# A change to a kernel

A Trainium2 kernel in Tile. Each change is traced through the code before it is run; then its result is given, and at the end why.

## The inputs

From the reference program:

~~~python
D_MODEL = 1024
BATCH = 1
SEQ = 2048
DEPTH = 1
GLA_HEADS = 4
GLA_DK = 64
GLA_DV = 128
GLA_QK_WIDTH = GLA_HEADS * GLA_DK
GLA_WIDTH = GLA_HEADS * GLA_DV
GATE_RANK = 16
GATE_NORMALIZER = 16.0
CHUNK = 64
CONV_WIDTH = D_MODEL // 2
CONV_GROUPS = 8
CONV_K = 3
MIX_WIDTH = GLA_WIDTH + CONV_WIDTH
D_FF = int(math.ceil(8 * D_MODEL / 3 / 256) * 256)
NORM_EPS = 1e-6
COL_Q = GLA_QK_WIDTH
COL_K = GLA_QK_WIDTH
COL_V = GLA_WIDTH
COL_G = GLA_WIDTH
COL_A = GATE_RANK
COL_CB = CONV_WIDTH
COL_CC = CONV_WIDTH
COL_CH = CONV_WIDTH
IN_COLS = COL_Q + COL_K + COL_V + COL_G + COL_A + COL_CB + COL_CC + COL_CH
kernel_name = "hymba_gla_shortconv_block"
_drawn_inputs = setup_inputs
def setup_inputs(seed: int = 0) -> dict:
    key = jax.random.key(seed)
    ks = jax.random.split(key, 16)
    f32 = jnp.float32
    n = lambda k, shape, scale: (jax.random.normal(k, shape, f32) * scale)
    return {
        "x": n(ks[0], (BATCH, SEQ, D_MODEL), 1.0),
        "norm1_g": 1.0 + n(ks[1], (DEPTH, D_MODEL), 0.02),
        "w_in": n(ks[2], (DEPTH, D_MODEL, IN_COLS), D_MODEL ** -0.5),
        "w_gate_up": n(ks[3], (DEPTH, GATE_RANK, GLA_QK_WIDTH), GATE_RANK ** -0.5),
        "b_gate": n(ks[4], (DEPTH, GLA_QK_WIDTH), 0.01),
        "gla_norm_g": 1.0 + n(ks[5], (DEPTH, GLA_DV), 0.02),
        "conv_w": n(ks[6], (DEPTH, CONV_K, CONV_WIDTH), CONV_K ** -0.5),
        "w_out": n(ks[7], (DEPTH, MIX_WIDTH, D_MODEL), MIX_WIDTH ** -0.5),
        "norm2_g": 1.0 + n(ks[8], (DEPTH, D_MODEL), 0.02),
        "w_ffn_gate": n(ks[9], (DEPTH, D_MODEL, D_FF), D_MODEL ** -0.5),
        "w_ffn_up": n(ks[10], (DEPTH, D_MODEL, D_FF), D_MODEL ** -0.5),
        "w_ffn_down": n(ks[11], (DEPTH, D_FF, D_MODEL), D_FF ** -0.5),
        "norm_f_g": 1.0 + n(ks[12], (D_MODEL,), 0.02),
    }
def setup_inputs(seed=0):
    import zlib
    import numpy as np
    out = dict(_drawn_inputs(seed))
    spreads = {}
    factors = {'b_gate': 8.0, 'gla_norm_g': 6.834, 'norm2_g': 4.98, 'norm_f_g': 2.887}
    for name, (base, spread) in spreads.items():
        noise = np.random.default_rng([zlib.crc32(name.encode()), seed]).standard_normal(out[name].shape)
        drawn = base * np.exp(spread * noise) if base else spread * noise
        out[name] = __import__('jax').numpy.asarray(drawn.astype(out[name].dtype))
    for name, factor in factors.items():
        out[name] = (out[name] * factor).astype(out[name].dtype)
    return out
~~~

## The kernel

This version passes the check below. Parts that the changes do not touch are left out, as marked.

~~~python
from contextlib import ExitStack
from collections import deque
from itertools import chain
import concourse.bass as bass
import concourse.tile as tile
from concourse import mybir
from concourse._compat import with_exitstack
from concourse.masks import make_identity
F32 = mybir.dt.float32
F32R = mybir.dt.float32r
U32 = mybir.dt.uint32
AF = mybir.ActivationFunctionType
ALU = mybir.AluOpType
PSUM = bass.MemoryType.PSUM
DRAM = bass.MemoryType.DRAM
P = 128
D = 1024
SEQ = 2048
PB = 512
NB = SEQ // PB
KD = D // P
PT = PB // P
HEADS = 4
DFF = 2816
NF = DFF // P
GROUPS = (0, 2, 5, 8)
LAST_GROUP = GROUPS[-1]
EARLY = 7
EPS = 1e-6
PRODUCTS = [
    ("A11", "B11"), ("S1", "T1"), ("S2", "T2"), ("A12", "B21"),
    ("S3", "T3"), ("S4", "B22"), ("A22", "T4"),
]
LATER = ("B21", "T3", "B22", "T4")
WHOLE = ("T3", "B22", "T4")
C_G1, C_G2, C_GF, C_BG, C_GN, C_CW = 0, 8, 16, 24, 26, 27
N_SMALL = 39
@with_exitstack
def tile_hymba_block(ctx, tc, x, xt, win, wa, wgu, wout, wffn, wdown, wdown_first, small, out):
    nc = tc.nc
    act, dve, pool, pe = nc.scalar, nc.vector, nc.gpsimd, nc.tensor
    def pool_of(name, bufs, **kw):
        return ctx.enter_context(tc.tile_pool(name=name, bufs=bufs, **kw))
    const = pool_of("const", 1)
    opp = pool_of("opp", 28)
    rawp = pool_of("rawp", 2)
    wqp = pool_of("wqp", 4)
    tp = pool_of("tp", 9)
    tiny = pool_of("tiny", 2)
    ps = pool_of("ps", 8, space=PSUM)
    dram = pool_of("dram", 1, space=DRAM)
    mixing = ExitStack()
    mixer = mixing.enter_context(tc.tile_pool(name="mixer", bufs=1))
    mtiny = mixing.enter_context(tc.tile_pool(name="mtiny", bufs=2))
    bx = [mixing.enter_context(tc.tile_pool(name="bx", bufs=11)), None]
    ident = mixer.tile([P, P], F32, name="ident")
    make_identity(nc, ident)
    ones = const.tile([P, P], F32, name="ones")
    dve.memset(ones[:], 1.0)
    mask = mixer.tile([P, 2, P], F32, name="mask")
    dve.memset(mask[:], 1.0)
    pool.affine_select(
        out=mask[:], in_=mask[:], compare_op=ALU.is_ge, fill=0.0, base=0,
        pattern=[[0, 2], [1, P]], channel_multiplier=-1,
    )
    one_t = ones[:, 0:1]
    eps = const.tile([P, 1], F32, name="eps")
    dve.memset(eps[:], EPS)
    sml = const.tile([P, N_SMALL], F32, name="sml")
    nc.sync.dma_start(sml[:], small)
    wgu_sb = mixer.tile([64, 256], F32, name="wgu_sb")
    wa_sb = mixer.tile([P, 23 * 32], F32R, name="wa_sb")
    dve.memset(wa_sb[:].bitcast(F32), 0.0)
    scores = mixer.tile([P, HEADS, P], F32, name="scores")
    dve.memset(scores[:], 0.0)
    carry = mixer.tile([P, HEADS, P], F32, name="carry")
    dve.memset(carry[:], 0.0)
    state = [mixer.tile([P, P], F32, name=f"state{i}") for i in range(2)]
    halo = mixer.tile([P, 4, 2], F32, name="halo")
    dve.memset(halo[:], 0.0)
    def scratch(name, n):
        return [
            [dram.tile([P, PB], F32, name=f"{name}{b}_{i}") for i in range(n)] for b in range(NB)
        ]
    s_kq, s_d, s_v, s_g = scratch("sk", 4), scratch("sd", 2), scratch("sv", 4), scratch("sg", 4)
    s_x1 = scratch("sx", KD)
    s_mix = [[dram.tile([P, 2, PB], F32, name=f"sm{b}_{k}") for k in range(4)] for b in range(NB)]
    s_gla = [dram.tile([P, HEADS, 2, PB], F32, name=f"sgla{b}") for b in range(NB)]
    s_act = [
        [
            {
                n: dram.tile([P, 2, PB], F32, name=f"sa{half}_{m}_{n}")
                for n in ("B11", "B12", "B21", "B22", "T1", "T2", "T3", "T4")
            }
            for m in range(NF // 2)
        ]
        for half in range(2)
    ]
    s_h2 = {n: [dram.tile([P, PB], F32, name=f"sf{n}_{k}") for k in range(4)] for n in LATER}
    def made_ahead(name, whole):
        return dram.tile([P, PB] if whole else [P, 2, PB], F32, name=name)
    s_h2p = {
        n: [made_ahead(f"sh{n}_{k}", True) for k in range(4)] for _, n in PRODUCTS
    }
    s_h1 = {
        n: [made_ahead(f"si{n}_{k}", n in WHOLE) for k in range(4)] for _, n in PRODUCTS
    }
    def col(c):
        return sml[:, c : c + 1]
    def bank(name="mm"):
        return ps.tile([P, PB], F32, name=name, tag="mm")
    def tt(name):
        return tp.tile([P, PB], F32, name=name, tag="t")
    def bt(name, shape=(P, PB)):
        return bx[0].tile(list(shape), F32, name=name, tag="b")
    def load(dst, src):
        return nc.sync.dma_start(dst, src)
    def store(dst, src):
        return nc.sync.dma_start(dst, src)
    last_hi, raw_loads = [], []
    strict, queue = [], {}
    def placed(engine, make):
        with ExitStack() as stack:
            if strict and engine in queue:
                stack.enter_context(tc.issue_after(queue[engine].ins))
            i = make()
        if strict:
            queue[engine] = i
        return i
    def split(src, hi, lo, rest="dve"):
        last_hi[:] = [placed("act", lambda: act.activation(hi, src, AF.Copy))]
        minus = (dve if rest == "dve" else pool).tensor_tensor
        return placed(rest, lambda: minus(lo, src, hi.bitcast(F32), ALU.subtract))
    def rsqrt(y, v, l, y0):
        placed("act", lambda: act.activation(l, v, AF.Ln))
        placed("act", lambda: act.activation(y0, l, AF.Exp, scale=-0.5))
        newton(y, v, l, y0)
    def newton(y, v, l, y0):
        placed("dve", lambda: dve.tensor_tensor(l, y0, y0, ALU.mult))
        placed("dve", lambda: dve.scalar_tensor_tensor(l, l, -0.5, v, ALU.mult, ALU.mult))
        placed("dve", lambda: dve.scalar_tensor_tensor(y, l, 1.5, y0, ALU.add, ALU.mult))
    def column_rstd(ssq, n, rb=None):
        rb = ssq if rb is None else rb
        tot = bank("tot")
        pe.matmul(tot[:], ones[:], ssq[:], start=True, stop=True)
        finish_rstd(rb, tot, n)
        return rb
    def both_rstd(ssq, rb):
        tot = [bank("tot") for _ in range(2)]
        for j in range(2):
            pe.matmul(tot[j][:], ones[:], ssq[j][:], start=True, stop=True)
        l, y0 = [[bt(n) for _ in range(2)] for n in ("l", "y0")]
        with tc.issue_after(last_silu[0].ins):
            last_exp[:] = [act.preload_act_table_set("natural_log_exp_and_others")]
# ... lines 155 to 167 left out
    def finish_rstd(v, tot, n, rb=None):
        l, y0 = bt("l"), bt("y0")
        act.activation(l[:], tot[:], AF.Ln, bias=eps[:], scale=1.0 / n)
        act.activation(y0[:], l[:], AF.Exp, scale=-0.5)
        dve.tensor_scalar(v[:], tot[:], 1.0 / n, EPS, ALU.mult, ALU.add)
        newton((v if rb is None else rb)[:], v[:], l[:], y0[:])
    background = []
    pace, ahead, hurry = [0], [], []
    def step():
        while background:
            try:
                next(background[0])
                return
            except StopIteration:
                background.pop(0)
    def tick():
        pace[0] += 1
        if pace[0] % 2 == 0 or hurry:
            step()
        elif ahead and pace[0] % 4 == 1:
            next(ahead[0], None)
    def begun(work, n):
        for _ in range(n):
            next(work)
            yield
    def together(*works):
        works = list(works)
        while works:
            works = [w for w in works if next(w, works) is None]
            yield
    def unhurried():
        hurry.clear()
        yield
    def pause(n):
        for _ in range(n):
            yield
    def drain_background(until=lambda: False):
        while background and not until():
            step()
    def split_op(src):
        o = opp.tile([P, 2, PB], F32R, name="op", tag="op")
        split(src, o[:, 0, :], o[:, 1, :])
        return o
    def no_operands():
        return {b: [] for _, b in PRODUCTS}
    def combine(src, g, rb, put):
        order = [kj for k in range(4) for kj in ((k, 0), (k, 1), (k + 4, 1), (k + 4, 0))]
        ahead = deque()
        def fetch():
            if order:
                k, j = order.pop(0)
                h = bt("h")
                load(h[:], src(k, j))
                ahead.append((k, j, h))
        def quad():
            k, j, h = ahead.popleft()
            fetch()
            with tc.issue_after(last_plus[0].ins):
                scaled(col(g + k), rb[j], h)
            return h
        fetch()
        fetch()
        for k in range(4):
            b11 = quad()
            put("B11", k, b11)
            yield
            b12, t1 = quad(), bt("t1")
            pool.tensor_tensor(t1[:], b12[:], b11[:], ALU.subtract)
            put("T1", k, t1)
            yield
            b22 = quad()
            pool.tensor_tensor(t1[:], b22[:], t1[:], ALU.subtract)
            put("T2", k, t1)
            yield
            pool.tensor_tensor(b12[:], b22[:], b12[:], ALU.subtract)
            put("T3", k, b12)
            yield
            b21 = quad()
            put("B21", k, b21)
            yield
            pool.tensor_tensor(t1[:], b21[:], t1[:], ALU.subtract)
            put("T4", k, t1)
            yield
            put("B22", k, b22)
            yield
    def build_first(h, raw):
# ... lines 254 to 257 left out
        def turn(n, i, rest="dve"):
            w[n] = weight_quarter(raw[:, i, :], rest)
        def fill(n):
            for _ in range(n):
                q = w["A11"][:, 0, :]
                placed("pe", lambda: pe.matmul(warm[:], q[:, 0:P], q, start=True, stop=True))
# ... lines 264 to 272 left out
        def scale():
            k, j = next(scale_next, (None, None))
            if j is not None:
                placed("dve", lambda: scaled(col(C_G1 + k), rbs[j], h[k, j]))
# ... lines 277 to 281 left out
        for k, j in places:
# ... lines 283 to 285 left out
            x = opp.tile([P, 2, PB], F32R, name="op", tag="op")
# ... lines 287 to 308 left out
        def difference(n, ks, beside=False):
            for k in ks:
                yy, aa, bb = [h[k + dk, j][:] for dk, j in terms[n]]
                if beside:
                    pool.tensor_tensor(yy, aa, bb, ALU.subtract)
                else:
                    placed("dve", lambda: dve.tensor_tensor(yy, aa, bb, ALU.subtract))
        def parts(n, ks):
            for k in ks:
                dk, j = terms[n][0]
                ops[n].append(split_op(h[k + dk, j][:]))
        return ops, [(r, j, o[r, j], True) for j in range(2) for r in range(2)], difference, parts
    def plain_unit(src, ops):
        with tc.issue_after(last_load[0].ins):
            raw = raw_weights(src)
        us, columns = [], (("B11", "B21"), ("B12", "B22"))
        rows_of = (0, 1), (3, 2)
        w = {0: [weight_quarter(raw[:, i, :]) for i in rows_of[0]]}
        for r in range(2):
            for j in range(2):
                o = bank()
                if (r, j) == (0, 1):
                    w[1] = [weight_quarter(raw[:, i, :]) for i in rows_of[1]]
                for i, n in enumerate(columns[j]):
                    for k in range(4):
                        product_step(o, w[r][i], ops[n], k, i == 0)
                    tick()
                us.append((r, j, settled(o, True), False))
        return us
    beside = []
    def weight_quarter(src, rest="dve"):
        n = src.shape[-1]
        if n > PB // 2:
            beside.clear()
            h = wqp.tile([P, 2, PB], F32R, name="wq", tag="wq")[:, :, 0:n]
        elif beside:
            h = beside.pop()
        else:
            both = wqp.tile([P, 2, PB], F32R, name="wq", tag="wq")
            beside.append(both[:, :, PB // 2 : PB // 2 + n])
            h = both[:, :, 0:n]
        split(src, h[:, 0, :], h[:, 1, :], rest)
        return h
    def raw_weights(src):
        n = src.shape[-1]
        raw = rawp.tile([P, 4 * PB], F32, name="raw", tag="raw")[:, 0 : 4 * n]
        raw = raw.rearrange("p (a n) -> p a n", a=4)
        raw_loads.append(load(raw, src))
        return raw
    def unit_weights(w, src, raw=None):
        raw = raw_weights(src) if raw is None else raw
        n = src.shape[-1]
        a11, a12, a22, a21 = [raw[:, i, :] for i in range(4)]
        s1 = rawp.tile([P, PB], F32, name="s1", tag="s1", bufs=1)[:, 0:n]
        w["A11"] = weight_quarter(a11)
        pool.tensor_tensor(s1, a21, a22, ALU.add)
        pool.tensor_tensor(a21, a11, a21, ALU.subtract)
        pool.tensor_tensor(a11, s1, a11, ALU.subtract)
        w["S1"] = weight_quarter(s1)
        yield
        w["S2"] = weight_quarter(a11)
        w["A12"] = weight_quarter(a12)
        w["S3"] = weight_quarter(a21)
        pool.tensor_tensor(a12, a12, a11, ALU.subtract)
        w["S4"] = weight_quarter(a12)
        w["A22"] = weight_quarter(a22)
    def product_step(o, w, op, k, first, s=slice(0, PB)):
        n = len(op)
        c = slice(k * P, (k + 1) * P)
        wh, wl = w[:, 0, c], w[:, 1, c]
        xh, xl = op[k][:, 0, s], op[k][:, 1, s]
        pe.matmul(o[:, s], wh, xh, start=first and k == 0, stop=False, skip_group_check=True)
        pe.matmul(o[:, s], wh, xl, start=False, stop=False, skip_group_check=True)
        return pe.matmul(o[:, s], wl, xh, start=False, stop=k == n - 1, skip_group_check=True)
    begun_weights, last_plus = [], []
    def begin_weights(src):
        w = {}
        making = unit_weights(w, src)
        next(making)
        begun_weights.append((w, making))
    def unit(src, ops, into=None, raw=None, onto=None):
# ... lines 390 to 396 left out
        def mul(i, o=None):
            first = o is None
            o = bank() if first else o
            n, m = PRODUCTS[i]
            split_whole(late.pop(i, ()))
            for k in range(len(ops[m])):
                product_step(o, w[n], ops[m], k, first)
            tick()
            return o
        def copied(name, o, at):
            if onto is not None:
                return plus(onto[at], o)
            t = tt(name) if into is None else into[at]
            act.activation(t[:], o[:], AF.Copy)
            return t
        def plus(t, o):
            last_plus[:] = [dve.tensor_tensor(t[:], o[:], t[:], ALU.add)]
            return t
# ... lines 415 to 426 left out
        if into or onto:
            copied("c21", oa, (1, 0))
        return [(0, 0, c11, False), (1, 1, c22, False), (0, 1, c12, False), (1, 0, oa, True)]
    def settled(c, in_psum):
        if not in_psum:
            return c
        s = tt("c11")
        act.activation(s[:], c[:], AF.Copy)
        return s
    last_silu, last_exp, late = [], [], {}
    def silu(c, in_psum):
        s = tt("sg") if in_psum else c
        with ExitStack() as stack:
            if last_exp:
                stack.enter_context(tc.issue_after(last_exp[0].ins))
            last_silu[:] = [act.activation(s[:], c[:], AF.Silu)]
        return s
    def row_stats(b):
        ssq = mtiny.tile([P, PT, 2], F32, name="ssq", tag="ssq")
        def fetch(t):
            xs = [bt("xn") for _ in range(2)]
            for e, xn in enumerate(xs):
                r0 = b * PB + t * P
                load(xn[:], x[r0 : r0 + P, e * PB : (e + 1) * PB])
            return xs
        nxt = fetch(0)
        yield
        for t in range(PT):
# ... lines 455 to 457 left out
            for e, xn in enumerate(xs):
                with tc.issue_after(queue["act"].ins):
                    act.activation(xn[:], xn[:], AF.Square, accum_out=ssq[:, t, e : e + 1])
            yield
        dve.tensor_tensor(ssq[:, :, 0], ssq[:, :, 0], ssq[:, :, 1], ALU.add)
        mean_square(ssq)
        rbs[b] = rows_rstd(ssq)
    def mean_square(ssq):
        v = ssq[:, :, 0]
        placed("dve", lambda: dve.tensor_scalar(v, v, 1.0 / D, EPS, ALU.mult, ALU.add))
    def rows_rstd(ssq):
        v = ssq[:, :, 0]
        l, y0 = [mtiny.tile([P, PT], F32, name=n, tag=n) for n in ("rl", "ry")]
        rsqrt(v, v, l[:], y0[:])
        rep = bt("rep", (P, PT, P))
        all4 = v.rearrange("p (t c) -> p t c", c=1).to_broadcast([P, PT, P])
        placed("dve", lambda: dve.tensor_copy(rep[:], all4))
        rb_ps = bank("rb_ps")
        for t in range(PT):
            to = rb_ps[:, t * P : (t + 1) * P]
            placed("pe", lambda: pe.transpose(to, rep[:, t, :], ident[:]))
        return rb_ps
    rbs, raws, last_load, rows, squares = {}, {}, [], {}, {}
    def row_squares(b, t):
        placed("act", lambda: act.activation(
            rows[b, t], rows[b, t], AF.Square, accum_out=squares[b][:, t, 0:1]
        ))
    def first_loads():
        raw = rawp.tile([P, 4, PB], F32, name="raw", tag="raw")
        def load_rows(b, ts):
            if b not in squares:
                squares[b] = mtiny.tile([P, PT, 2], F32, name="ssq", tag="ssq")
            for t in ts:
                xr = opp.tile([P, 2 * PB], F32, name="xr", tag="op")
                rows[b, t] = xr[:]
                r0 = b * PB + t * P
                load(xr[:], x[r0 : r0 + P, :])
        def load_columns(b, ks):
            for k in ks:
                h = raws[k, b] = tt("h") if len(raws) < 6 else bt("h")
                last_load[:] = [load(h[:], xt[b, :, k, :])]
        load_rows(0, range(PT))
        for i in (0, 3, 1, 2):
            raw_loads.append(load(raw[:, i, :], win[0][:, i, :]))
        load_columns(0, range(4))
        for ts, ks in (((0, 1), (4, 5)), ((2,), (6,)), ((3,), (7,))):
            load_rows(1, ts)
            load_columns(0, ks)
        load_columns(1, range(KD))
        return raw
    def scaled(g, rb, h):
        return dve.scalar_tensor_tensor(h[:], h[:], g, rb[:], ALU.mult, ALU.mult)
    def gate_weights():
        raw = bt("wa", (P, KD, 32))
        load(raw[:], wa)
        top = wa_sb[:, 0 : 12 * 32].rearrange("p (k e c) -> p k e c", e=6, c=16)
        low = wa_sb[:, 12 * 32 : 20 * 32].rearrange("p (k e c) -> p k e c", e=4, c=16)
        r0, r1 = raw[:, 0:4, 0:16], raw[:, 4:8, 0:16]
        split(r0, top[:, :, 2, :], top[:, :, 3, :])
        split(r0, top[:, :, 4, :], top[:, :, 5, :])
        split(r1, low[:, :, 2, :], low[:, :, 3, :])
        strict.clear()
        yield
    def opening(difference, parts):
        for ks in ((0, 1), (2, 3)):
            difference("T1", ks)
            parts("T1", ks)
            yield
        difference("T3", range(4), True)
        for ks in ((0, 1), (2, 3)):
            difference("T2", ks)
            parts("T2", ks)
            yield
        begin_weights(win[2])
        difference("T4", range(4), True)
        yield
        for ks in ((0, 1), (2, 3)):
            parts("T3", ks)
            yield
        yield
        for k in range(4):
            parts("T4", (k,))
            yield
    def h1_ahead():
        def put(n, k, h):
            if n in WHOLE:
                store(s_h1[n][k][:], h[:])
                return
            hi, lo = [bx[0].tile([P, PB], F32R, name=e, tag="b") for e in ("hi", "lo")]
            split(h[:], hi[:], lo[:])
            for e, y in enumerate((hi, lo)):
                store(s_h1[n][k][:, e, :], y[:].bitcast(F32))
        yield from combine(lambda k, j: xt[2 + j, :, k, :], C_G1, (rbs[2], rbs[3]), put)
    def load_pairs(src):
        ops = no_operands()
        for _, n in PRODUCTS:
            ops[n] = [(load_whole if n in WHOLE else load_pair)(p) for p in src[n]]
        return ops
    def load_whole(src):
        o = opp.tile([P, 2, PB], F32R, name="op", tag="op")
        load(o[:, 1, :].bitcast(F32), src[:])
        split(o[:, 1, :].bitcast(F32), o[:, 0, :], o[:, 1, :])
        return o
    def load_pair(src):
        o = opp.tile([P, 2, PB], F32R, name="op", tag="op")
        load(o[:].bitcast(F32), src[:])
        return o
    def gate(half, ops):
        a = bank("a_ps")
        names = "B11", "T1", "B21", "B22"
        for n in names:
            for k in range(4):
                q = {"B11": 3 * k + 1, "T1": 3 * k, "B21": 2 * k + 13, "B22": 2 * k + 12}[n]
                w = wa_sb[:, 32 * q : 32 * q + P]
                for e in range(2):
                    pe.matmul(
                        a[:], w, ops[n][k][:, e, :], start=(n, k, e) == ("B11", 0, 0),
                        stop=n == "B22" and k == 3 and e == 1, skip_group_check=True,
                    )
        a_sb = bt("a_sb")
        act.activation(a_sb[:], a[:], AF.Copy)
        yield
        for j in range(2):
            small = decays[2 * half + j] = [
                mtiny.tile([P, 2, PT], F32, name=n, tag=n, bufs=4) for n in ("em", "dn", "el")
            ]
            for i in range(2):
                z, r = bank("z"), slice(32 * j, 32 * j + 32)
                pe.matmul(
                    z[:], wgu_sb[r, i * P : (i + 1) * P], a_sb[r, :], start=True, stop=True
                )
                forget_gate(2 * half + j, i, z, *small)
                yield
    def forget_gate(b, i, z, em, dn, el):
        bg = col(C_BG + i)
        t1, t2 = bt("g1"), bt("g2")
        act.activation(t1[:], z[:], AF.Abs, bias=bg)
        dve.tensor_scalar(t2[:], z[:], bg, 0.0, ALU.add, ALU.min)
        act.activation(t1[:], t1[:], AF.Exp, scale=-1.0)
        act.activation(t1[:], t1[:], AF.Ln, bias=one_t)
        dve.tensor_tensor(t2[:], t2[:], t1[:], ALU.subtract)
        for t in range(PT):
            s = slice(t * P, (t + 1) * P)
            dve.tensor_tensor_scan(t1[:, s], ones[:], t2[:, s], 0.0, ALU.mult, ALU.add)
        bs = t1.rearrange("p (a b) -> p a b", b=P)
        dd = t2.rearrange("p (a b) -> p a b", b=P)
        act.activation(em[:, i, :], bs[:, :, 63], AF.Exp, scale=1.0 / 16.0)
        dve.tensor_tensor(dd, bs, bs[:, :, 63:64].to_broadcast([P, PT, P]), ALU.subtract)
        act.activation(el[:, i, :], dd[:, :, P - 1], AF.Exp, scale=1.0 / 16.0)
        dve.tensor_tensor(dn[:, i, :], em[:, i, :], el[:, i, :], ALU.mult)
        store(s_d[b][i][:], t2[:])
    def in_proj(half, ops, first=None, raws=()):
        def units():
            for u in range(12) if half else (0, 1, 2, 3, 6, 7, 8, 4, 5, 9, 10, 11):
                if half or u > 1:
                    us = unit(win[u], ops, raw=raws[u] if u < len(raws) else None)
                else:
                    us = plain_unit(win[u], ops) if u else first
                if half == 0 and u == 1:
                    del ops["B12"]
                yield us
# ... lines 619 to 624 left out
        for i0 in (0, 2):
            if not half and i0:
                hurry.append(True)
                output_gate(half, units)
                hurry.clear()
            cc = {(r, j): settled(c, p) for r, j, c, p in next(units)}
            ch = {(r, j): c for r, j, c, _ in next(units)}
            for r in range(2):
                i = i0 + r
                left = halo[:, i, :]
                for j in range(2):
                    s = tp.tile([P, PB + 2], F32, name="u", tag="t")
# ... lines 637 to 647 left out
            for r, j, c, _ in next(units):
                y = cc[r, j]
                dve.tensor_tensor(y[:], c[:], y[:], ALU.mult)
                hi = tp.tile([P, PB], F32R, name="hi", tag="t")
                split(y[:], hi[:], y[:].bitcast(F32R))
                dst = s_mix[2 * half + j][i0 + r]
                store(dst[:, 0, :], hi[:].bitcast(F32))
                store(dst[:, 1, :], y[:])
    def output_gate(half, units):
        for i0 in (0, 2):
            for r, j, c, p in next(units):
                store(s_g[2 * half + j][i0 + r][:], silu(c, p)[:])
        background.append(gla_half(half))
# ... lines 661 to 683 left out
    def gla_load(b, t):
        s = slice(t * P, (t + 1) * P)
        kq, e, vt, g = [bt(n, (P, 4, P)) for n in ("kq", "ee", "vt", "gt")]
        for dst, src in ((kq, s_kq[b]), (e[:, 2:4, :], s_d[b]), (vt, s_v[b]), (g, s_g[b])):
            for i, r in enumerate(src):
                load(dst[:, i, :], r[:, s])
        act.activation(e[:, 0:2, :], e[:, 2:4, :], AF.Exp, scale=-1.0 / 16.0)
        act.activation(e[:, 2:4, :], e[:, 2:4, :], AF.Exp, scale=1.0 / 16.0)
# ... lines 692 to 696 left out
    def gla_scores(b, t, kq, kt, v, g):
        sc = [ps.tile([P, 2, P], F32, name="sc", tag="mm") for _ in range(2)]
        for i in range(2):
            for e in range(2):
                r = slice(64 * e, 64 * e + 64)
                pe.matmul(sc[e][:, i, :], kq[r, i, :], kq[r, 2 + i, :], start=True, stop=True)
        smv = scores.rearrange("p (i e) c -> p e i c", e=2)
        for e in range(2):
            dve.copy_predicated(smv[:, e], mask[:].bitcast(U32), sc[e][:])
        kt_ps = ps.tile([P, 2, P], F32, name="kt_ps", tag="mm")
        for i in range(2):
            pe.transpose(kt_ps[:, i, :], kq[:, i, :], ident[:])
        v_ps = ps.tile([P, HEADS, P], F32, name="v_ps", tag="mm")
        for h in range(HEADS):
            pe.transpose(v_ps[:, h, :], v[:, h, :], ident[:])
        act.activation(kt[:, 0:2, :], kt_ps[:], AF.Copy)
        act.activation(v[:], v_ps[:], AF.Copy)
        if b or t:
            em = decays[b][0]
            for h in range(HEADS):
                i, r = h // 2, slice(64 * (h % 2), 64 * (h % 2) + 64)
                act.activation(carry[r, h, :], state[i][r, :], AF.Copy, scale=em[r, i, t : t + 1])
        return kq, kt, v, g
    def gla_outputs(b, t, kq, kt, v, g):
        first = b == 0 and t == 0
        _, dn, el = decays[b]
        o = ps.tile([P, HEADS, P], F32, name="o_ps", tag="mm")
        for h in range(HEADS):
            pe.matmul(o[:, h, :], scores[:, h, :], v[:, h, :], start=True, stop=first)
            if not first:
                pe.matmul(o[:, h, :], kq[:, 2 + h // 2, :], carry[:, h, :], start=False, stop=True)
        if b < NB - 1 or t < PT - 1:
            kv = ps.tile([P, 2, P], F32, name="kv", tag="mm")
            for i in range(2):
                for e in range(2):
                    pe.matmul(
                        kv[64 * e : 64 * e + 64, i, :], kt[:, i, 64 * e : 64 * e + 64],
                        v[:, 2 * i + e, :], start=True, stop=True,
                    )
            for i in range(2):
                last = el[:, i, t : t + 1]
                if first:
                    dve.tensor_scalar(state[i][:], kv[:, i, :], last, None, ALU.mult)
                else:
                    kvs = mtiny.tile([P, P], F32, name="kvs", tag="kvs", bufs=1)
                    dve.tensor_scalar(kvs[:], kv[:, i, :], last, None, ALU.mult)
                    dve.scalar_tensor_tensor(
                        state[i][:], state[i][:], dn[:, i, t : t + 1], kvs[:], ALU.mult, ALU.add
                    )
        ssq, l, y0 = [mtiny.tile([P, HEADS], F32, name=n, tag=n) for n in ("hsq", "hl", "hy")]
        sq = mtiny.tile([P, P], F32, name="sq", tag="rep")
        for h in range(HEADS):
            act.activation(sq[:], o[:, h, :], AF.Square, accum_out=ssq[:, h : h + 1])
        dve.tensor_scalar(ssq[:], ssq[:], 1.0 / P, EPS, ALU.mult, ALU.add)
        rsqrt(ssq[:], ssq[:], l[:], y0[:])
        osb = bt("osb", (P, HEADS, P))
        rs = ssq[:].rearrange("p (h c) -> p h c", c=1).to_broadcast([P, HEADS, P])
        dve.tensor_tensor(osb[:], o[:], rs, ALU.mult)
        return osb, g
    def gla_finish(b, t, osb, g):
        ot = ps.tile([P, HEADS, P], F32, name="ot", tag="mm")
        for h in range(HEADS):
            pe.transpose(ot[:, h, :], osb[:, h, :], ident[:])
        dve.scalar_tensor_tensor(osb[:], ot[:], col(C_GN), g[:], ALU.mult, ALU.mult)
        split(osb[:], g[:].bitcast(F32R), osb[:].bitcast(F32R))
        for e, y in enumerate((g, osb)):
            store(s_gla[b][:, :, e, t * P : (t + 1) * P], y[:])
    def plain_weights(src, n):
        raw = rawp.tile([P, 4, PB], F32, name="raw", tag="raw")
        load(raw[:, 0:n, :], src)
        for i in range(n):
            h = weight_quarter(raw[:, i, :])
            for k in range(4):
                yield h[:, 0, k * P : (k + 1) * P], h[:, 1, k * P : (k + 1) * P]
    def sum_squares(ssq, y, first):
        if first:
            act.activation(ssq[:], y, AF.Square)
        else:
            q = tt("q")
            act.activation(q[:], y, AF.Square)
            pool.tensor_tensor(ssq[:], ssq[:], q[:], ALU.add)
    def build_mix(half):
        def pair(b, k):
            return load_pair(s_gla[b][:, k] if k < HEADS else s_mix[b][k - HEADS])
        return [[pair(2 * half + j, k) for j in range(2)] for k in range(KD)]
    def out_proj(half, ops, ahead=None, rest=None):
        ssq = []
        ws = chain.from_iterable(plain_weights(wout[u], 4) for u in range(4))
        for d0 in range(0, KD, 2):
            o = {(e, j): bank() for e in range(2) for j in range(2)}
            for k in range(KD):
                for e in range(2):
                    wh, wl = next(ws)
                    for j in range(2):
                        m = ops[k][j]
                        pe.matmul(o[e, j][:], wh, m[:, 0, :], start=k == 0, stop=False)
                        pe.matmul(o[e, j][:], wh, m[:, 1, :], start=False, stop=False)
                    for j in range(2):
                        pe.matmul(
                            o[e, j][:], wl, ops[k][j][:, 0, :], start=False, stop=k == KD - 1
                        )
                if k == 3:
                    ys = {}
                    for e in range(2):
                        for j in range(2):
                            ys[e, j] = tt("y")
                            load(ys[e, j][:], xt[2 * half + j, :, d0 + e, :])
                if half:
                    for _ in range(1 if d0 == KD - 2 else 2):
                        next(rest if d0 == KD - 2 else ahead, None)
                tick()
            if d0 == 0:
                ssq += [
                    tiny.tile([P, PB], F32, name=f"ssx{j}", tag=f"ssx{j}", bufs=1)
# ... lines 811 to 820 left out
    def h2_first(ssq, ops):
# ... lines 822 to 824 left out
        for j in range(2):
            rb.append(tiny.tile([P, PB], F32, name="rb2", tag="rb"))
            column_rstd(ssq[j], D, rb[j])
            yield
        def put(n, k, h):
            if n in LATER:
                store(s_h2[n][k][:], h[:])
            else:
                ops[n].append(split_op(h[:]))
        yield from combine(lambda k, j: s_x1[j][k][:], C_G2, rb, put)
    def h2_rest(ops):
        hs = deque()
        order = [(n, k) for n in LATER for k in range(4)]
        def fetch():
            if order:
                n, k = order.pop(0)
                h = bt("h")
                load(h[:], s_h2[n][k][:])
                hs.append((n, h))
        for _ in range(4):
# ... lines 845 to 851 left out
    def h2_ahead(ssq):
        for _ in range(3):
            yield
        rb = [bank("rb_ps") for _ in range(2)]
        yield from both_rstd(ssq, rb)
        def put(n, k, h):
            store(s_h2p[n][k][:], h[:])
        yield from combine(lambda k, j: s_x1[2 + j][k][:], C_G2, rb, put)
    def load_h2():
        ops, loads = no_operands(), raw_loads[-1]
        for _, n in PRODUCTS:
            for k in range(4):
                o = opp.tile([P, 2, PB], F32R, name="op", tag="op")
                with tc.issue_after(loads.ins):
                    load(o[:, 1, :].bitcast(F32), s_h2p[n][k][:])
                ops[n].append(o)
        return ops
    def split_whole(ops):
        for o in ops:
            split(o[:, 1, :].bitcast(F32), o[:, 0, :], o[:, 1, :])
    def ffn_up(half, ops, raw=None):
        for m in range(NF // 2):
# ... lines 874 to 880 left out
            b11, b12, b21, b22 = [sg[r, j] for r in range(2) for j in range(2)]
            t1, t2, t3, t4 = [bt(n) for n in ("t1", "t2", "t3", "t4")]
            for y, p, q in ((t1, b12, b11), (t2, b22, t1), (t3, b22, b12), (t4, b21, t2)):
                pool.tensor_tensor(y[:], p[:], q[:], ALU.subtract)
            values = [("B11", b11), ("B21", b21), ("B22", b22)]
            if half == 1 and m >= LAST_GROUP:
                values.append(("B12", b12))
            values += [("T1", t1), ("T2", t2), ("T3", t3), ("T4", t4)]
            background.insert(0, split_later(s_act[half][m], values))
    def split_later(dst, values):
        for n, y in values:
            store_split(dst[n], y)
            yield
    def store_split(dst, y):
        o = bx[1].tile([P, 2, PB], F32R, name="so", tag="so")
        split(y[:], o[:, 0, :], o[:, 1, :])
        store(dst[:], o[:].bitcast(F32))
    def act_op(half, m, n):
        o = opp.tile([P, 2, PB], F32R, name="op", tag="op")
        load(o[:].bitcast(F32), s_act[half][m][n][:])
        return o
    def ffn_down(half):
        y, early = {}, {}
        raw = raw_weights(wdown_first[0])
        def group_op(m, n):
            return early.pop((m, n)) if (m, n) in early else act_op(half, m, n)
        for u, m0 in enumerate(GROUPS):
# ... lines 908 to 912 left out
            if last and half:
                begun = set()
                ssq = [
                    tiny.tile([P, PB], F32, name=f"ssx{j}", tag=f"ssx{j}", bufs=1) for j in range(2)
                ]
            for d0 in range(0, KD, 2):
# ... lines 919 to 923 left out
                if u == 0:
                    for d in (d0, d0 + 1):
                        if d < KD - 1:
                            pair = opp.tile([P, 2, PB], F32, name="y", tag="op")
                        for j in range(2):
                            y[d, j] = pair[:, j, :] if d < KD - 1 else bt("y")[:]
                    into = {(r, j): y[d0 + r, j] for r in range(2) for j in range(2)}
                    unit(src, ops, into, raw if d0 == 0 else None)
                    continue
                xs = []
                if u < 3:
                    for d in (d0, d0 + 1):
                        xs.append((y[d, u - 1], bt("x1")))
                        load(xs[-1][1][:], s_x1[2 * half + u - 1][d][:])
                if last and half and d0 == KD - 2:
                    last_unit(src, ops, [act_op(half, m, "B12") for m in ms], y, ssq)
# ... lines 940 to 952 left out
    def finish_later(half):
        ssq = [
            tiny.tile([P, PB], F32, name=f"ssx{j}", tag=f"ssx{j}", bufs=1) for j in range(2)
        ]
        for j in range(2):
            for d in range(KD):
                y = bt("y")
                load(y[:], s_x1[2 * half + j][d][:])
                yield
                sum_squares(ssq[j], y[:], d == 0)
        yield
        rb = [bank("rb_ps"), None]
        yield from both_rstd(ssq, rb)
        for j in range(2):
            if j:
                rb[1] = bank("rb_ps")
                act.activation(rb[1][:], ssq[1][:], AF.Copy)
            for d in range(KD):
                y = bt("y")
                load(y[:], s_x1[2 * half + j][d][:])
                yield
                dve.scalar_tensor_tensor(y[:], y[:], col(C_GF + d), rb[j][:], ALU.mult, ALU.mult)
                store(out[2 * half + j, :, d, :], y[:])
    def last_unit(src, ops, b12, y, ssq):
        raw = raw_weights(src)
        w = [weight_quarter(raw[:, i, :]) for i in (0, 1, 3, 2)]
        columns = (ops["B11"], ops["B21"]), (b12, ops["B22"])
        with tc.issue_after(last_hi[0].ins):
            act.preload_act_table_set("natural_log_exp_and_others")
        known = bt("known", (P, P + KD))
        means, gains = known[:, 0:P], known[:, P : P + KD]
        dve.memset(means, 1.0 / D)
        dve.tensor_scalar(gains, sml[:, C_GF : C_GF + KD], -0.5, None, ALU.mult)
        halves = slice(0, PB // 2), slice(PB // 2, PB)
        whole = slice(0, PB)
        queues = {}
        def queued(eng, issue):
            with ExitStack() as stack:
                if eng in queues:
                    stack.enter_context(tc.issue_after(queues[eng].ins))
                queues[eng] = issue()
        def steps(o, r, j, s):
            for i in range(2):
                for k in range(len(b12)):
                    queued(pe, lambda: product_step(o, w[2 * r + i], columns[j][i], k, i == 0, s))
                    yield
        def product(r, j, s):
            o = bank()
            for _ in steps(o, r, j, s):
                pass
            return o
        def residual(o, r, j, s):
            yy = y[KD - 2 + r, j][:, s]
            queued(dve, lambda: dve.tensor_tensor(yy, o[:, s], yy, ALU.add))
            q = tt("q")
            act.activation(q[:, s], yy, AF.Square)
            return q
        def summed(tot, q, s, first=False, last=False):
            queued(pe, lambda: pe.matmul(tot[:, s], means, q[:, s], start=first, stop=last))
        def logs(j, tot, s):
            l, y0 = bt("l"), bt("y0")
            act.activation(l[:, s], tot[:, s], AF.Ln, bias=eps[:])
            act.activation(y0[:, s], l[:, s], AF.Exp, scale=-0.5)
            return l, y0
        def factor(j, tot, s, l, y0):
            rb = bank("rb")
            queued(dve, lambda: dve.tensor_tensor(l[:, s], y0[:, s], y0[:, s], ALU.mult))
            queued(
# ... lines 1021 to 1032 left out
        def scale(ds, j, s, rb):
            for d in ds:
                yy, g = y[d, j][:, s], gains[:, d : d + 1]
                queued(
                    dve,
                    lambda: dve.scalar_tensor_tensor(yy, yy, g, rb[:, s], ALU.mult, ALU.mult),
                )
                store(out[2 + j, :, d, s], yy)
        def scale_beside(ds, j, s):
            for d in ds:
                yy = y[d, j][:, s]
                pool.tensor_tensor(yy, yy, ssq[j][:, s], ALU.mult)
                store(out[2 + j, :, d, s], yy)
# ... lines 1046 to 1050 left out
        sa, sb = halves
        tot = [bank("tot") for _ in range(3)]
        o = product(0, 0, whole)
        q = residual(o, 0, 0, whole)
# ... lines 1055 to 1060 left out
        pool.tensor_tensor(ssq[1][:, sa], ssq[1][:, sa], p[:, sa], ALU.add)
        summed(tot[0], ssq[0], whole, first=True)
        o = bank()
        for n, _ in enumerate(steps(o, 1, 1, sa)):
            if n == 2:
                summed(tot[0], q7, whole, last=True)
        l0 = logs(0, tot[0], whole)
        p7 = residual(o, 1, 1, sa)
        o = product(0, 1, sb)
        summed(tot[1], ssq[1], sa, first=True)
        rb0 = factor(0, tot[0], whole, *l0)
        act.activation(ssq[0][:], rb0[:], AF.Copy)
        scale_beside(range(KD - 1), 0, whole)
        scale((KD - 1,), 0, whole, rb0)
        r = residual(o, 0, 1, sb)
        o = bank()
        for n, _ in enumerate(steps(o, 1, 1, sb)):
            if n == 0:
                summed(tot[1], p7, sa, last=True)
        l1 = logs(1, tot[1], sa)
        summed(tot[2], ssq[1], sb, first=True)
        summed(tot[2], r, sb)
        rb1 = factor(1, tot[1], sa, *l1)
        r7 = residual(o, 1, 1, sb)
        scale((0, 1), 1, sa, rb1)
        summed(tot[2], r7, sb, last=True)
        l2 = logs(1, tot[2], sb)
        scale((2, 3, 4, 5, 6, 7), 1, sa, rb1)
        rb2 = factor(1, tot[2], sb, *l2)
        act.activation(ssq[1][:, sb], rb2[:, sb], AF.Copy)
        scale_beside((0, 1), 1, sb)
        scale((2, 3, 4, 5, 6, 7), 1, sb, rb2)
    act.preload_act_table_set("natural_log_exp_and_others")
    strict.append(True)
    raw = first_loads()
    for i in range(4):
        load(wgu_sb[16 * i : 16 * i + 16, :], wgu[0:16, :])
    ops, first, difference, parts = build_first(raws, raw)
    hurry.append(True)
    background.extend(
        [
            opening(difference, parts), gate_weights(), gate(0, ops),
            together(row_stats(2), row_stats(3)), unhurried(), h1_ahead(),
        ]
    )
    in_proj(0, ops, first)
    drain_background(lambda: len(background) < 2)
    raws = [raw_weights(win[u]) for u in range(2)]
    ops = load_pairs(s_h1)
    first_gla = background.pop(0)
    background.extend([begun(first_gla, 10), gate(1, ops), first_gla])
    in_proj(1, ops, raws=raws)
    drain_background(lambda: (1, PT - 1) in done)
    ssq = out_proj(0, build_mix(0))
    drain_background(lambda: (3, PT - 1) in done)
    h2 = no_operands()
    ssq = out_proj(1, build_mix(1), h2_first(ssq, h2), h2_rest(h2))
    ahead.append(h2_ahead(ssq))
    mixing.close()
    bx[:] = [
        ctx.enter_context(tc.tile_pool(name=n, bufs=bufs, reuse_waits="tile"))
        for n, bufs in (("fx", 11), ("fo", 3))
    ]
    ffn_up(0, h2)
    ffn_down(0)
    raw = raw_weights(wffn[0])
    ffn_up(1, load_h2(), raw)
# ... lines 1128 to 1131 left out
_INS = ["x", "xt", "win", "wa", "wgu", "wout", "wffn", "wdown", "wdown_first", "small"]
_OUTS = [((NB, P, KD, PB), "float32")]
def _layout(i):
# ... lines 1135 to 1140 left out
    def tiles(m, c0):
        return m[:, c0 : c0 + P].reshape(-1, P, P)
    def unit(m, c0, c1):
        t0, t1 = tiles(m, c0), tiles(m, c1)
        quads = [t0[:4], t0[4:], t1[4:], t1[:4]]
        return np.stack(quads).transpose(2, 0, 1, 3).reshape(P, 4, PB)
# ... lines 1147 to 1150 left out
    wa[:, :, :16] = w[:, a : a + 16].reshape(KD, P, 16).transpose(1, 0, 2)
    wgu = np.zeros((4, 32, 256), w.dtype)
    wgu[:, :16] = np.asarray(i["w_gate_up"])[0]
    wg, wu = np.asarray(i["w_ffn_gate"])[0], np.asarray(i["w_ffn_up"])[0]
    ff = []
    for m in range(NF // 2):
        ff += [unit(s, 2 * m * P, (2 * m + 1) * P) for s in (wg, wu)]
    def stream(m, n, group):
        t = np.stack([tiles(m, d * P) for d in range(KD)])
        t = t.reshape(KD // group, group, -1, P, P).transpose(0, 2, 1, 3, 4).reshape(n, 16, P, P)
        return t.transpose(0, 2, 1, 3).reshape(n, P, 4, PB)
    wd = np.asarray(i["w_ffn_down"])[0]
    def down(m0, n):
        us = []
        for d0 in range(0, KD, 2):
            t0, t1 = [tiles(wd, (d0 + e) * P)[2 * m0 : 2 * (m0 + n)] for e in range(2)]
            us.append(np.stack([t0[0::2], t0[1::2], t1[1::2], t1[0::2]]))
        return np.stack(us).transpose(0, 3, 1, 2, 4).reshape(-1, P, 4, n * P)
# ... lines 1169 to 1178 left out
    return {
# ... lines 1180 to 1182 left out
        "wa": wa,
        "wgu": wgu.reshape(P, 256),
        "wout": c(stream(np.asarray(i["w_out"])[0], 4, 2)),
        "wffn": c(np.stack(ff)),
# ... lines 1187 to 1190 left out
def kernel(**inputs):
# ... lines 1192 to 1199 left out
    for name in _INS:
        a = given[name]
        arrays[f"in_{name}_dram"] = a
        args.append(
            nc.dram_tensor(
# ... lines 1205 to 1207 left out
    for i, (shape, dtype) in enumerate(_OUTS):
        dt = _mybir.dt.from_np(_np.dtype(dtype))
        args.append(nc.dram_tensor(f"out_{i}_dram", shape, dt, kind="ExternalOutput").ap())
    with _tile.TileContext(nc, schedule_with_timeline_sim=True) as tc:
        tile_hymba_block(tc, *args)
    r = _run(nc, [arrays], core_ids=[0])
# ... lines 1214 to 1216 left out
~~~

## The check

Each version is built for the chip and then run in the instruction-level simulator with its race detector on. The run must end, and the outputs must be finite and agree with the reference within bounds. A version can fail by a data race, a semaphore race, a deadlock, NaN or inf, wrong values, a read of memory that it has not written, or a refusal by the build. The simulator fills memory that was never written with NaN and refuses most reads of bytes that still belong to an earlier tile. Tile gives a tile its slot at its first write; tiles of one tag take their slots in the order in which the code first writes them, while other ready work may be reordered; a deadlock over slots is found when the kernel is built.

## Change 1, to the kernel above

~~~diff
--- before.py
+++ after.py
@@ -68,7 +68,7 @@
     dve.memset(eps[:], EPS)
     sml = const.tile([P, N_SMALL], F32, name="sml")
     nc.sync.dma_start(sml[:], small)
-    wgu_sb = mixer.tile([64, 256], F32, name="wgu_sb")
+    wz = mixer.tile([P, 2, 256], F32R, name="wz")
     wa_sb = mixer.tile([P, 23 * 32], F32R, name="wa_sb")
     dve.memset(wa_sb[:].bitcast(F32), 0.0)
     scores = mixer.tile([P, HEADS, P], F32, name="scores")
@@ -510,12 +510,19 @@
     def gate_weights():
         raw = bt("wa", (P, KD, 32))
         load(raw[:], wa)
-        top = wa_sb[:, 0 : 12 * 32].rearrange("p (k e c) -> p k e c", e=6, c=16)
-        low = wa_sb[:, 12 * 32 : 20 * 32].rearrange("p (k e c) -> p k e c", e=4, c=16)
-        r0, r1 = raw[:, 0:4, 0:16], raw[:, 4:8, 0:16]
-        split(r0, top[:, :, 2, :], top[:, :, 3, :])
-        split(r0, top[:, :, 4, :], top[:, :, 5, :])
-        split(r1, low[:, :, 2, :], low[:, :, 3, :])
+        wgu_sb = bt("wgu_sb", (P, 256))
+        for i in range(8):
+            load(wgu_sb[16 * i : 16 * i + 16, :], wgu[0:16, :])
+        top = wa_sb[:, 0 : 12 * 32].rearrange("p (m f b e c) -> p m f b e c", m=2, f=3, b=2, e=2)
+        low = wa_sb[:, 12 * 32 : 20 * 32].rearrange("p (m f b e c) -> p m f b e c", m=2, f=2, b=2, e=2)
+        r0, r1 = [
+            raw[:, s, 0:16].rearrange("p (m b) c -> p m b c", m=2) for s in (slice(0, 4), slice(4, 8))
+        ]
+        for m in range(2):
+            for f in (1, 2):
+                split(r0[:, m], top[:, m, f, :, 0, :], top[:, m, f, :, 1, :])
+            split(r1[:, m], low[:, m, 1, :, 0, :], low[:, m, 1, :, 1, :])
+        split(wgu_sb[:], wz[:, 0, :], wz[:, 1, :])
         strict.clear()
         yield
     def opening(difference, parts):
@@ -567,25 +574,30 @@
         names = "B11", "T1", "B21", "B22"
         for n in names:
             for k in range(4):
-                q = {"B11": 3 * k + 1, "T1": 3 * k, "B21": 2 * k + 13, "B22": 2 * k + 12}[n]
+                m, b = divmod(k, 2)
+                q = b + {"B11": 6 * m + 2, "T1": 6 * m, "B21": 4 * m + 14, "B22": 4 * m + 12}[n]
                 w = wa_sb[:, 32 * q : 32 * q + P]
                 for e in range(2):
                     pe.matmul(
                         a[:], w, ops[n][k][:, e, :], start=(n, k, e) == ("B11", 0, 0),
                         stop=n == "B22" and k == 3 and e == 1, skip_group_check=True,
                     )
-        a_sb = bt("a_sb")
+        a_sb = bx[0].tile([P, PB], F32R, name="a_sb", tag="b")
         act.activation(a_sb[:], a[:], AF.Copy)
+        for j in range(2):
+            hi, lo = [slice(64 * j + 32 * e, 64 * j + 32 * e + 32) for e in range(2)]
+            dve.tensor_tensor(a_sb[lo, :], a[hi, :], a_sb[hi, :].bitcast(F32), ALU.subtract)
         yield
         for j in range(2):
             small = decays[2 * half + j] = [
                 mtiny.tile([P, 2, PT], F32, name=n, tag=n, bufs=4) for n in ("em", "dn", "el")
             ]
             for i in range(2):
-                z, r = bank("z"), slice(32 * j, 32 * j + 32)
-                pe.matmul(
-                    z[:], wgu_sb[r, i * P : (i + 1) * P], a_sb[r, :], start=True, stop=True
-                )
+                z = bank("z")
+                for e in range(2):
+                    r = slice(64 * j, 64 * j + 64 - 32 * e)
+                    w = wz[r, e, i * P : (i + 1) * P]
+                    pe.matmul(z[:], w, a_sb[r, :], start=e == 0, stop=e == 1)
                 forget_gate(2 * half + j, i, z, *small)
                 yield
     def forget_gate(b, i, z, em, dn, el):
@@ -744,12 +756,11 @@
                         state[i][:], state[i][:], dn[:, i, t : t + 1], kvs[:], ALU.mult, ALU.add
                     )
         ssq, l, y0 = [mtiny.tile([P, HEADS], F32, name=n, tag=n) for n in ("hsq", "hl", "hy")]
-        sq = mtiny.tile([P, P], F32, name="sq", tag="rep")
+        osb = bt("osb", (P, HEADS, P))
         for h in range(HEADS):
-            act.activation(sq[:], o[:, h, :], AF.Square, accum_out=ssq[:, h : h + 1])
+            act.activation(osb[:, h, :], o[:, h, :], AF.Square, accum_out=ssq[:, h : h + 1])
         dve.tensor_scalar(ssq[:], ssq[:], 1.0 / P, EPS, ALU.mult, ALU.add)
         rsqrt(ssq[:], ssq[:], l[:], y0[:])
-        osb = bt("osb", (P, HEADS, P))
         rs = ssq[:].rearrange("p (h c) -> p h c", c=1).to_broadcast([P, HEADS, P])
         dve.tensor_tensor(osb[:], o[:], rs, ALU.mult)
         return osb, g
@@ -1093,8 +1104,6 @@
     act.preload_act_table_set("natural_log_exp_and_others")
     strict.append(True)
     raw = first_loads()
-    for i in range(4):
-        load(wgu_sb[16 * i : 16 * i + 16, :], wgu[0:16, :])
     ops, first, difference, parts = build_first(raws, raw)
     hurry.append(True)
     background.extend(
~~~

### Trace

1. The hunks in order.
 - Setup: `wgu_sb` [64,256] F32 leaves `mixer`; `wz` [P,2,256] F32R enters.
 - `gate_weights`: `wgu_sb` becomes a "b" tile filled by eight DMAs; `wa_sb` gets a new 32-column block order; `wz` is filled by a split.
 - `gate`: `q` is recomputed; `a_sb` becomes F32R; two DVE subtractions fill its rows 32:64 and 96:128; each `z` takes two matmuls.
 - `gla_outputs`: `sq` (`mtiny`, tag "rep") goes, and `osb` is first written by the Squares.
 - Tail: four early loads of `wgu_sb` go.

2. Do the new views fit? `top` has 384 columns = 2·3·2·2·16, so c is 16. `low` has 256 = 2·2·2·2·16, again 16. `top[:, m, f, :, 0, :]` is [P,2,16], and `r0[:, m]` is [P,2,16] with k = 2m+b. The shapes agree. In 32-column blocks, r0 of chunk k lies at 6m+2f+b for f = 1, 2; r1 lies at 12+4m+2+b. Blocks with f = 0, and 20 to 22, stay zero from `dve.memset(wa_sb[:].bitcast(F32), 0.0)`.

3. Does each window of 128 columns put the right weights on output rows 0:32 (j=0) and 64:96 (j=1)? Row 0 takes block q, row 64 takes block q+2.
 - B11, k=0: q=2, blocks 2 and 4, both chunk 0. k=1: q=3, blocks 3 and 5, both chunk 1. k=3: q=9, blocks 9 and 11, chunk 3.
 - T1, k=0: q=0, blocks 0 (zero) and 2. k=1: q=1, blocks 1 (zero) and 3. k=3: q=7, blocks 7 (zero) and 9.
 - B21, k=0: q=14, blocks 14 and 16 (f=0, zero). k=1: q=15, blocks 15 and 17 (zero). k=3: q=19, blocks 19 and 21 (zero).
 - B22, k=0: q=12, blocks 12 (zero) and 14. k=3: q=17, blocks 17 (zero) and 19.
 
 So j=0 sums B11 and B21, and j=1 sums B11+T1 = B12 and B22, as the old windows did on rows 0:32 and 32:64. The last window ends at 32·19+128 = 736 = 23·32, inside `wa_sb`.

4. Rows 32:64 get foreign products: B11, k=0, block 3 is chunk 1's weight. Do they reach `z`? The Copy puts them in `a_sb`, but the subtraction writes `a_sb[lo, :]` with lo = 32:64 for j=0 and 96:128 for j=1. The foreign rows are replaced before the `z` matmuls that read them, by Tile's read-after-write tracking. They are also written and finite, so nothing unwritten is copied. Closed.

5. Is the arithmetic complete? Within a hi block, rows 0:16 carry the weights' high parts and 16:32 their low parts; `wgu_sb` repeats its 16 rows eight times, so both meet the same gate weights. For e=0, r is 64 rows: wz-hi times (a-hi + a-lo). For e=1, r is 32 rows: wz-lo times a-hi. That is the three-product form of `product_step`; only lo·lo is dropped. The factors are finite and the loss is of the size already accepted elsewhere.

6. Are the operands legal? `dve.tensor_tensor(a_sb[lo, :], a[hi, :], a_sb[hi, :].bitcast(F32), ALU.subtract)` has one PSUM input and one SBUF input, inside the one-PSUM-input limit in the Trainium skill's PSUM page. Both start in quadrant 0 (or 2); the output starts in quadrant 1 (or 3). The VectorE page's `is_A` needs two SBUF tensor inputs in different quadrants; there is one SBUF input, so it does not apply. Its held rule judges input and output start quadrants separately and treats a change as a hold. The output is SBUF, so no PSUM write-width rule arises. No compute operand steps partitions outside dim 0.

7. Does the `z` pair collide in PSUM? Both matmuls write the same bank with row tiles starting at 64j, one of 64 rows and one of 32. The page warns of different row tiles in one bank. Here the second tile's rows lie inside the first's, so both occupy the same row group rather than disjoint ones able to run concurrently, and the Trainium skill's TensorE page says MATMULs start and complete in program order. The start flag clears and sets the whole bank over four quadrants; the second then adds. Starts of 0 and 64 are row positions that page allows. The residual doubt is a builder rule on F32R at fewer than 128 rows, about which nothing is stated.

8. Who writes `wz` before it is read? `split(wgu_sb[:], wz[:, 0, :], wz[:, 1, :])` covers all 128 rows, and loads 0..7 fill rows 0:128 first. `gate(0, ops)` stands after `gate_weights()` in `background`; `gate(1)` follows far later, and `mixer` closes only at `mixing.close()`. No other printed line names the removed `wgu_sb`.

9. Can the extra "b" tile deadlock? There are 11 slots. `first_loads` places 16 `h` tiles: 6 in `tp`, 10 in "b". `wa` and `wgu_sb` make two more. `gate_weights()` comes after `opening`, whose last trip is `parts("T4", (3,))`; the printed users of the `h` tiles precede it. The releases needed come from earlier code, and `placed` adds edges only from earlier to later. With `h` free, two slots are ample. Some of `build_first` is left out; the printed lines show no later reader.

10. `osb` moves before the Squares. No "b" tile is first written between its old and new place: `rsqrt` uses `hsq`, `hl`, `hy`. Readers of `kq`, `kt`, `v`, `scores` come before it in code, so no slot it might need waits on the Squares. Each Square writes osb[:, h, :]; the `tensor_tensor` then overwrites all 512 columns, ordered by write-after-write tracking. `ssq` is unchanged.

11. Space, padding to 32 bytes: `opp` 114688, `rawp` 18432, `wqp` 16384, `tp` 9·2080=18720, "b" 22528, `tiny` 8192, `const` 704, old `mixer` 10656, old `mtiny` 2304. The sum is 212608 of about 208 KiB. `wz` is 2048 against 1024, so +1024; tag "rep" gives back 2·512 = 1024 if no omitted line uses it. The net is 0: still 212608. Printed `rep` in `rows_rstd` is a "b" tile, so it does not keep the tag alive.

12. Weighing: block order, foreign rows, product terms, slots and space all close. The riskiest new access is the read of `a_sb` rows 32:64 and 96:128 by the `z` matmuls, closed by the DVE subtractions that replace them. What remains is an unstated builder rule for partial-row F32R matmuls or the quadrant shift. The forecast is a pass.

Verdict before the run: it passes the check (chance of passing: 84 in 100).

### Result

The version passed the check. It also gave the right result on a Trainium2 chip.

## Why change 1 passed

A near version deadlocked:

~~~text
DeadlockException: Deadlock detected!
Tile rep_552 (needed by I-553, InstTensorCopy from kernel.py::474) is waiting for a slot of tag 'b' of pool 'bx' (bufs=11); all of that tag's slots are held by h_502, h_506, h_508, h_510, h_512, h_514, h_516, h_518, h_520, h_522, wgu_sb_524.
Tile raw_884 (needed by I-885, InstDMACopy from kernel.py::117) is waiting for a slot of tag 'raw' (without tag= or offset=, a tile's tag is its name) of pool 'rawp' (bufs=2); all of that tag's slots are held by raw_469, raw_767.
If the tiles on a line above must be live at the same time, raise bufs= for their tag or give some of them another tag.
[cut]
~~~

From that version to this one:

~~~diff
--- before.py
+++ after.py
@@ -511,4 +511,7 @@
         raw = bt("wa", (P, KD, 32))
         load(raw[:], wa)
+        wgu_sb = bt("wgu_sb", (P, 256))
+        for i in range(8):
+            load(wgu_sb[16 * i : 16 * i + 16, :], wgu[0:16, :])
         top = wa_sb[:, 0 : 12 * 32].rearrange("p (m f b e c) -> p m f b e c", m=2, f=3, b=2, e=2)
         low = wa_sb[:, 12 * 32 : 20 * 32].rearrange("p (m f b e c) -> p m f b e c", m=2, f=2, b=2, e=2)
@@ -1102,7 +1105,4 @@
     strict.append(True)
     raw = first_loads()
-    wgu_sb = bt("wgu_sb", (P, 256))
-    for i in range(8):
-        load(wgu_sb[16 * i : 16 * i + 16, :], wgu[0:16, :])
     ops, first, difference, parts = build_first(raws, raw)
     hurry.append(True)
~~~

The easiest place to break is the eleven slots of tag "b". `first_loads` makes 16 `h` tiles: six go to `tp` and ten to "b". One slot is left for `rep` in `rows_rstd`. `rep` is filled by a copy and transposed into `rb_ps`, and `scaled(col(C_G1 + k), rbs[j], h[k, j])` needs that result, so the `h` slots cannot come free before `rep`.

The near version wrote `wgu_sb` right after `raw = first_loads()`. Its message lists ten `h` tiles and `wgu_sb_524` as holders, with `rep_552` waiting. The reader that would free `wgu_sb` is `split(wgu_sb[:], wz[:, 0, :], wz[:, 1, :])` in `gate_weights`. That split comes after `rep` in code, and while `strict` is set `placed` queues it behind earlier work on the same engine. So neither kind of holder could let go: a cycle. The waiting `raw_884` is likely a follow-on.

In the passing version `wgu_sb = bt("wgu_sb", (P, 256))` stands in `gate_weights`, after `opening` in `background`. By the message's own account a tag's slots are finite, and by the check's rule tiles of one tag are first written in code order. `rep` therefore takes the eleventh slot, and `wgu_sb` comes after the `h` tiles can drain.

The trace in hindsight. Step 9 decided it: it counted ten `h` tiles in "b" and rested on `gate_weights()` coming after `opening`. It did not name `rep`, the tile that needs the last slot; step 11 mentions it only as a "b" tile. The call that makes `rep` early lies in left-out lines, as step 9 partly allowed.

Step 7 is false in "both occupy the same row group": the first matmul has 64 rows and covers two 32-row strips, the second has 32 rows and covers one of them. The strips still overlap.

The sum in step 11 recounts to 212608 of about 208 KiB, and the blocks of step 3 recount as written. The result settles step 7's doubt about partial-row F32R matmuls and step 6's quadrant shift: the build accepted both, and the chip's result was right.

To carry over. When a tile moves into a shared tag, count the tiles of that tag already held at its first write, and check that a later tile which must come before those are released still has a slot.
